# A change to a kernel

A Trainium2 kernel in raw Bass. Each change is traced through the code before it is run; then its result is given, and at the end why.

## The inputs

From the reference program:

~~~python
D_MODEL = 1024
BATCH = 1
SEQ = 512
DEPTH = 1
HEAD_DIM = 64
BLK = 128
NEG_INF = -1e30
SWA_WINDOW = 128
A_Q_HEADS = 4
A_KV_HEADS = 2
A_GROUP = A_Q_HEADS // A_KV_HEADS
A_COLS = (A_Q_HEADS + 2 * A_KV_HEADS) * HEAD_DIM
DILATED_PAIRS = ((128, 1), (512, 4), (2048, 16))
B_N_GROUPS = len(DILATED_PAIRS)
B_HEADS_PER_GROUP = 4
B_HEADS = B_N_GROUPS * B_HEADS_PER_GROUP
B_COLS = 3 * B_HEADS * HEAD_DIM
SEQ_ALIGN = BLK * max(d for _, d in DILATED_PAIRS)
C_HEADS = 8
C_NOPE = 64
C_ROPE = 32
C_V = 64
Q_LORA = 256
KV_LORA = 128
ROPE_THETA = 10000.0
C_COLS = Q_LORA + KV_LORA + C_ROPE
N_IN = A_COLS + B_COLS + C_COLS
D_MIX = A_Q_HEADS * HEAD_DIM + B_HEADS_PER_GROUP * HEAD_DIM + C_HEADS * C_V
N_BUCKETS = 32
MAX_DISTANCE = 2048
N_BIAS_HEADS = A_Q_HEADS + B_HEADS
N_GROUPS = 4
EXPERTS_PER_GROUP = 8
N_EXPERTS = N_GROUPS * EXPERTS_PER_GROUP
TOP_K = 2
D_EXPERT = 256
ROW_BLK = 256
DEEPNORM_ALPHA = (2 * DEPTH) ** 0.25
DEEPNORM_BETA = (8 * DEPTH) ** -0.25
def setup_inputs(seed=0):
    out = dict(first_inputs(seed))
    for name, value in second_inputs(seed + 1).items():
        if name != "x":
            out[name + "_2"] = value
    return out
def setup_inputs(seed=0):
    import zlib
    import numpy as np
    out = dict(_drawn_inputs(seed))
    spreads = {}
    factors = {'sinks': 8.0,
     'rel_bias': 3.714,
     'mla_q_norm': 7.32,
     'mla_kv_norm': 3.995,
     'b_route_group': 4.434,
     'b_route_expert': 3.605,
     'norm_cross_2': 8.0,
     'norm_mem_2': 8.0,
     'norm_ffn_2': 2.768,
     'ev_attn_qk_gain_2': 8.0,
     'ev_mlstm_gain_2': 5.754,
     'od_na_qk_gain_2': 8.0,
     'od_na_rpb_2': 7.076,
     'od_diff_qk_gain_2': 7.369,
     'od_diff_lambda_2': 3.546,
     'od_diff_gain_2': 7.238,
     'ca_qk_gain_2': 8.0}
    for name, (base, spread) in spreads.items():
        noise = np.random.default_rng([zlib.crc32(name.encode()), seed]).standard_normal(out[name].shape)
        drawn = base * np.exp(spread * noise) if base else spread * noise
        out[name] = jnp.asarray(drawn.astype(out[name].dtype))
    for name, factor in factors.items():
        out[name] = (out[name] * factor).astype(out[name].dtype)
    return out
~~~

## The kernel

This version passes the check below. Parts that the changes do not touch are left out, as marked.

~~~python
import math
import numpy as np
import concourse.bass as bass
from concourse import mybir
from contextlib import ExitStack
F32 = mybir.dt.float32
F32R = mybir.dt.float32r
U32 = mybir.dt.uint32
ALU = mybir.AluOpType
ACT = mybir.ActivationFunctionType
AX_X = mybir.AxisListType.X
P = 128
T, D = 512, 1024
NB, KD = T // P, D // P
HD = 64
NEG = -1e30
A_HEADS, A_KV = 4, 2
B_GROUPS, B_HEADS = 3, 4
# ... lines 19 to 21 left out
C_QK = C_NOPE + C_ROPE
# ... lines 23 to 26 left out
N_GROUPS, PER_GROUP = 4, 8
N_EXPERTS, D_EXPERT = N_GROUPS * PER_GROUP, 256
ROWS = 64
N_OVER = (2 * T - 1) // ROWS
N_SLOT_BLOCKS = N_EXPERTS + N_OVER
ALPHA = 2 ** 0.25
GRID_W, NA_ROWS, NA_COLS = 64, 8, 16
# ... lines 34 to 38 left out
MEM = 256
# ... lines 40 to 44 left out
def constant_tables():
# ... lines 46 to 51 left out
    half = np.eye(GRID_W, dtype=f)[::-1]
# ... lines 53 to 67 left out
    def blocks(a):
# ... lines 69 to 79 left out
    names, parts, at, offs = list(out), [], 0, {}
# ... lines 81 to 98 left out
    nb = T5_BUCKETS // 2
# ... lines 100 to 106 left out
def column_layout():
# ... lines 108 to 113 left out
    at, offs = 0, {}
# ... lines 115 to 121 left out
class Tally:
    def __init__(self, sem, step, marks):
        self.sem, self.step, self.marks, self.n = sem, step, marks, 0
    def up(self, *event):
        self.n += self.step
        if event:
            self.marks[event] = (self.sem, self.n)
        return self.sem, self.step
    def note(self, *event):
        self.marks[event] = (self.sem, self.n)
    def now(self):
        return self.sem, self.n
class Quiet:
    def value_load(self, *_, **__):
        return 1
# ... lines 137 to 142 left out
        self.hi, self.lo = hi, lo
class Banks:
    def __init__(self, tiles):
        self.tiles, self.at = tiles, {}
# ... lines 147 to 151 left out
        before, self.freed[b], self.at[key] = self.freed[b], freed, b
# ... lines 153 to 157 left out
    def of(self, *key):
        return self.tiles[self.at.get(key, 0)]
class Region:
    def __init__(self, nc, at, end):
        self.nc, self.at, self.end, self.top = nc, at, end, at
    def tile(self, name, shape, dt=F32):
        size = (int(np.prod(shape[1:])) * 4 + 31) // 32 * 32
        t = self.nc.alloc_sbuf_tensor_at(name, shape, dt, offset=self.at)
        self.at += size
        assert self.at <= self.end, (name, self.at, self.end)
        self.top = max(self.top, self.at)
        return t
    def rest(self):
        return Region(self.nc, self.at, self.end)
class Lane:
    def __init__(self, tag, tallies, gu, down, gathered, stored, banks):
# ... lines 174 to 181 stand in the diff
    with ctx:
        marks, counting, tallies_all = {}, [True], []
        def sem(name):
            return ctx.enter_context(nc.semaphore(name))
        def landing(name):
            return tally_of(sem(name + "_landed"), 16)
# ... lines 188 to 190 left out
        def after(*event):
            if counting[0]:
                return marks.get(event, (TENSOR.sem, 1))
            return marks[event]
        TENSOR, VECTOR, SCALAR, GPSIMD = (tally_of(sem(n + "_done"), 1) for n in ("pe", "dve", "act", "pool"))
        W_IN = [landing(f"raw{i}") for i in range(N_RAW)]
        X_IN, CONST0, CONST1, COLS_IN, ROWS_IN = (landing(n) for n in ("x", "const0", "const1", "cols", "rows"))
        HOT_IN, TAB_IN, HOT2_IN, TAB2_IN, GB_IN, MEM_IN = (landing(n) for n in ("hot", "tab", "hot2", "tab2", "gb", "mem"))
        VECTORS = landing("vectors")
        COPIES = [landing(f"copies{i}") for i in range(4)]
# ... lines 201 to 207 stand in the diff
        main_banks = [ctx.enter_context(nc.psum_tensor(f"bank{i}", [P, 512], F32)) for i in range(8)]
        banks = Banks(main_banks)
        lanes = []
        for tag in ("first", "over"):
# ... lines 212 to 218 stand in the diff
                              Banks(main_banks) if lanes else banks))
        over_left = sem("over_left")
        FIRST, OVER = lanes
        lo_end, hi_end = (nc.sbuf_base + 31) // 32 * 32, nc.sbuf_usable_end // 32 * 32
        kept = Region(nc, lo_end, hi_end)
        n_const = max(a + w for a, w in OFF.values())
        n_col = max(a + w for a, w in COL.values())
        const = kept.tile("const", [P, n_const])
        cols = kept.tile("cols", [P, n_col])
# ... lines 228 to 239 stand in the diff
        hT = Halves(kept.tile("hT_hi", [P, KD, T], F32R), kept.tile("hT_lo", [P, KD, T], F32R))
        w_at = kept.at
        raws = [kept.tile(f"raw{i}", [P, RAW]) for i in range(N_RAW)]
        halves = [Halves(kept.tile(f"w_hi{i}", [P, RAW], F32R), kept.tile(f"w_lo{i}", [P, RAW], F32R)) for i in range(2)]
        stage_at = kept.at
        def region(at=None):
            return Region(nc, stage_at if at is None else at, hi_end)
        def con(name):
            a, w = OFF[name]
            return const[:, a:a + w]
# ... lines 250 to 255 left out
        ident = con("ident")
        n_first = OFF["ident"][1]
        def own(e, tally):
            if tally.n:
                e.wait_ge(*tally.now())
            return e
        def take(pe, key, *freed, hold=False, pool=banks):
            tile, before = pool.next(key, freed, hold)
            for event in before:
                pe.wait_ge(*after(*event))
            return tile
        def product(pe, dst, pairs, *event, tally=TENSOR):
            for i, (w, m) in enumerate(pairs):
                ins = pe.matmul(dst, w, m, start=(i == 0), stop=(i == len(pairs) - 1))
            ins.then_inc(*tally.up(*event))
# ... lines 271 to 279 left out
        def meet(e, stage):
            for name in ENGINES:
                e.wait_ge(*after("end", stage, name))
        stream, linear, split_early = [], {}, {}
        def plan(stage, *tasks, pooled=False, early=0):
            linear[stage] = []
            split_early[stage] = early
            for t, task in enumerate(tasks):
                kt, width = task["kt"], task["width"]
                nk = kt if kt * width <= RAW else RAW // width
# ... lines 290 to 299 left out
        def load(sp, i):
# ... lines 301 to 303 left out
            t, k0, nk = p["task"], p["k0"], p["nk"]
            place = raw[:, 0:nk * t["width"]].rearrange("p (k n) -> p k n", k=nk)
            for d, w, c0, n in t["cols"]:
                src = w.rearrange("(k p) n -> p k n", p=P)[:, k0:k0 + nk, c0:c0 + n]
# ... lines 308 to 333 left out
        def tensor_linear(pe, stage, inT):
            for i, t, k0, nk in linear[stage]:
# ... lines 336 to 341 left out
                for o, (form, *at) in enumerate(job["outs"]):
                    for k in range(nk):
                        c, first, last = k0 + k, k0 + k == 0, k0 + k == job["kt"] - 1
                        if form == "tok":
                            tok, at_c = slice(at[0] * P, (at[0] + 1) * P), slice(at[1], at[1] + at[2])
                            ins = product3(pe, accs[o][:, 0:at[2]], (inT.hi[:, c, tok], inT.lo[:, c, tok]),
                                           (whi[:, k, at_c], wlo[:, k, at_c]), first, last)
                        else:
                            at_c = slice(at[0], at[0] + P)
                            ins = product3(pe, accs[o][:, 0:at[1]], (whi[:, k, at_c], wlo[:, k, at_c]),
# ... lines 352 to 381 left out
        def scalar_out(a, stage, t, o, dst, scale=None):
            a.wait_ge(*after(stage, "sum", t, o))
            src = banks.of(stage, t, o)[:, 0:dst.shape[-1]]
# ... lines 385 to 388 left out
        def vector_out(v, stage, t, o, dst, scale=None):
            v.wait_ge(*after(stage, "sum", t, o))
            src = banks.of(stage, t, o)[:, 0:dst.shape[-1]]
# ... lines 392 to 395 left out
        def tensor_turn(pe, stage, kt, src, nb=NB):
            for k in range(kt):
                bank = take(pe, (stage, "turned", k), (stage, "lo", k))
                for b in range(nb):
                    ins = pe.transpose(bank[:, b * P:(b + 1) * P], src(b, k), ident)
# ... lines 401 to 415 left out
                    v.tensor_tensor(lo, bank, hi, ALU.subtract).then_inc(*VECTOR.up(stage, "lo", k))
                else:
                    v.scalar_tensor_tensor(lo, bank, gain(k), hi, ALU.mult, ALU.subtract).then_inc(*VECTOR.up(stage, "lo", k))
# ... lines 419 to 480 left out
        def scalar_stack(a, stage, heads, hi, gain=None):
# ... lines 482 to 489 left out
                v.scalar_tensor_tensor(low, banks.of(stage, "turned", h)[HD:, :], 1.0 if gain is None else gain[HD:, :],
                                       low.bitcast(F32), ALU.mult, ALU.subtract).then_inc(*VECTOR.up(stage, "lo", h))
        def vector_stack_keys(v, stage, heads, hi, lo, gain=None):
            for h in heads:
                v.wait_ge(*after(stage, "hi", h))
                v.scalar_tensor_tensor(lo(h), banks.of(stage, "turned", h)[:, :], 1.0 if gain is None else gain,
                                       hi(h).bitcast(F32), ALU.mult, ALU.subtract).then_inc(*VECTOR.up(stage, "lo", h))
# ... lines 497 to 693 left out
        mem = region()
# ... lines 695 to 705 left out
        copies = nc.dram_tensor("bias_copies", (BIAS_HEADS, P, NREL), F32, kind="Internal").ap()
# ... lines 707 to 845 left out
        mem = for_b
        qB = mem.tile("qB", [P, B_GROUPS * B_HEADS, T])
# ... lines 848 to 854 left out
        for n in range(NB):
            k0 = max(n - 1, 0)
            w, far = (n + 1 - k0) * P, (n + 1) * P
            for h in range(B_HEADS):
                sc, bi, vs = [], [], []
                for g_ in range(B_GROUPS):
# ... lines 861 to 863 left out
                    bi.append(bias0[:, h, 256 - w:256] if g_ == 0 else biasB[:, 4 * (g_ - 1) + h, 512 - far:512])
                    vs += [vB[g_][:, b, h * HD:(h + 1) * HD] for b in range(b0, n + 1)]
# ... lines 866 to 876 stand in the diff
            for t in range(5):
                for o in range(4):
                    pe.wait_ge(*after("B", "out", t, o))
            pe.wait_ge(*after("B", "zero"))
# ... lines 881 to 888 left out
        def scalar_b(a):
            def empty(a, t, o):
                if o == 0 and t < B_GROUPS:
                    scalar_queries(a, "B", t, o, *queries_b(t, o))
                elif o % 2 == 0:
                    scalar_out(a, "B", t, o, empty_b(t, o))
            scalar_linear(a, "B", empty)
            scalar_attend(a, attB, lambda a, i: scalar_biased(a, attB, i), follows="C")
            end("B", "act")
            meet(a, "B")
        def vector_b(v):
            def empty(v, t, o):
                if o == 1 and t < B_GROUPS:
                    vector_queries(v, "B", t, o, *queries_b(t, o))
                elif o % 2 == 1:
                    vector_out(v, "B", t, o, empty_b(t, o))
            vector_linear(v, "B", empty)
            v.wait_ge(*after("bias 0"))
            v.wait_ge(*after("bias B"))
            vector_attend(v, attB, lambda v, i: vector_biased(v, attB, i, biases_b[i]),
                          lambda v, n: vector_head_out(v, attB, n, invB, y[:, n, 256:512], HD), follows="C")
            end("B", "dve")
            meet(v, "B")
        mem = region()
        lat = mem.tile("lat", [P, NB, C_COLS])
        latT = mem.tile("latT", [P, 3, T])
        qC = mem.tile("qC", [P, C_HEADS, T])
        kC = mem.tile("kC", [P, C_HEADS, T])
# ... lines 917 to 943 left out
        def tensor_c(pe):
            tensor_linear(pe, "C", hT)
            pe.wait_ge(*after("C", "lat", NB - 1, 1))
            for k in range(3):
                bank = take(pe, ("C", "turned", k), ("C", "latT", k))
                for b in range(NB):
                    ins = pe.transpose(bank[:, b * P:(b + 1) * P], lat[:, b, k * P:(k + 1) * P], ident)
# ... lines 951 to 955 left out
            for b in range(NB):
# ... lines 957 to 964 left out
                for side, src in enumerate((q_tok[b % 2], k_tok[b % 2])):
                    for h0 in (0, 4):
                        bank = take(pe, ("C", "head", b, side, h0), ("C", "headT", b, side, h0))
                        for h in range(4):
                            ins = pe.transpose(bank[0:C_QK, h * P:(h + 1) * P], src[:, h0 + h, :], ident)
# ... lines 970 to 1071 left out
        mem = region()
# ... lines 1073 to 1077 left out
        def gpsimd_o(g):
            meet(g, "C")
            g.dma_start(gb1[:, :, :].rearrange("p a d -> p (a d)"), LN[:, 0:2 * D].to_broadcast([P, 2 * D])).then_inc(*GB_IN.up("gb1"))
        def tensor_o(pe):
            tensor_turn(pe, "yO", KD, y_block)
            pe.wait_ge(*after("yO", "lo", KD - 1))
            tensor_linear(pe, "O", hT)
# ... lines 1085 to 1090 left out
        def vector_o(v):
            vector_turn(v, "yO", KD, hT)
            def empty(v, t, o):
                half = slice(t * 512, (t + 1) * 512)
                v.wait_ge(*after("O", "sum", t, o))
                v.scalar_tensor_tensor(r1[:, o, half], x[:, o, half], ALPHA, banks.of("O", t, o)[:, :], ALU.mult, ALU.add,
                                       accum_out=sums1[:, o, t:t + 1]).then_inc(*VECTOR.up("O", "out", t, o))
            vector_linear(v, "O", empty)
            v.wait_ge(*after("gb1"))
# ... lines 1100 to 1111 stand in the diff
        em = mem.tile("em", [P, NB, NG, PER_GROUP])
        picked = mem.tile("picked", [P, 2, NB, NE])
        grp = mem.tile("grp", [P, NB, NG])
# ... lines 1115 to 1119 left out
        both = mem.tile("both", [P, NB, NE])
        per_e = mem.tile("per_e", [P, 6, NE])
        pair = mem.tile("pair", [P, NE, NE])
# ... lines 1123 to 1174 stand in the diff
            pe.wait_ge(*after("wr lo"))
            pe.wait_ge(*after("route", "lo", KD - 1))
            for b in range(NB):
                bank = take(pe, ("route", b), ("lg", b))
                blk = slice(b * P, (b + 1) * P)
                for k in range(KD):
                    ins = product3(pe, bank[:, 0:NG + NE], (hT.hi[:, k, blk], hT.lo[:, k, blk]),
                                   (wr.hi[:, k, :], wr.lo[:, k, :]), k == 0, k == KD - 1)
                ins.then_inc(*TENSOR.up("route", "sum", b))
            rank = take(pe, ("rank",), ("ranked",))
            total = take(pe, ("total",), ("counted",))
            pe.wait_ge(*after("both"))
            for b in range(NB):
# ... lines 1188 to 1197 stand in the diff
            scalar_turn(a, "route", KD, hT)
            a.wait_ge(*after("wr in"))
            a.copy(wr.hi[:, :, :], wr_raw[:, :, :]).then_inc(*SCALAR.up("wr hi"))
# ... lines 1201 to 1207 left out
        def vector_pick(v, dst, vals, n, best):
# ... lines 1209 to 1211 left out
            own(v, VECTOR).tensor_scalar(c, c, -1e4, 1e4, ALU.mult, ALU.add).then_inc(*VECTOR.up())
            own(v, VECTOR).tensor_tensor(c, c, iota[:, 0:n].unsqueeze(1).to_broadcast([P, NB, n]), ALU.add).then_inc(*VECTOR.up())
            own(v, VECTOR).tensor_reduce(least[:, :], c, AX_X, ALU.min).then_inc(*VECTOR.up())
# ... lines 1215 to 1221 stand in the diff
                            ALU.subtract).then_inc(*VECTOR.up("wr lo"))
            bias = rows[:, ROW_LAYOUT["b_group"][0]:ROW_LAYOUT["b_group"][0] + NG + NE]
            for b in range(NB):
                v.wait_ge(*after("route", "sum", b))
                v.tensor_tensor(lg[:, b, :], banks.of("route", b)[:, 0:NG + NE], bias, ALU.add).then_inc(*VECTOR.up("lg", b))
            vector_pick(v, grp[:, :, :], lg[:, :, 0:NG], NG, top[:, 0, :])
            own(v, VECTOR).tensor_tensor(eg[:, :, :], lg[:, :, 0:NG], last(top[:, 0, :], NG), ALU.subtract).then_inc(*VECTOR.up("eg"))
# ... lines 1229 to 1232 left out
            v.tensor_tensor(em[:, :, :, :], lg[:, :, NG:].rearrange("p b (g e) -> p b g e", g=NG),
                            grp[:, :, :].unsqueeze(3).to_broadcast(wide), ALU.mult).then_inc(*VECTOR.up())
            own(v, VECTOR).tensor_scalar(grp[:, :, :], grp[:, :, :], -1.0, -NEG, ALU.add, ALU.mult).then_inc(*VECTOR.up())
            own(v, VECTOR).tensor_tensor(em[:, :, :, :], em[:, :, :, :],
                                         grp[:, :, :].unsqueeze(3).to_broadcast(wide), ALU.add).then_inc(*VECTOR.up())
# ... lines 1238 to 1256 left out
            v.tensor_tensor(pair[:, :, :], iota.unsqueeze(1).to_broadcast(square),
                            iota.unsqueeze(2).to_broadcast(square), ALU.is_lt).then_inc(*VECTOR.up())
# ... lines 1259 to 1266 left out
            own(v, VECTOR).tensor_scalar(over_e[:, :], over_f[:, :], float(NE - 1), None, ALU.min).then_inc(*VECTOR.up())
            v.tensor_copy(over_n[:, :], last_row[:, NE - 1:NE]).then_inc(*VECTOR.up("over"))
            v.tensor_scalar(home, iota, float(ROWS), None, ALU.mult).then_inc(*VECTOR.up())
            v.tensor_scalar(away, first_row, float(ROWS), float((NE - 1) * ROWS), ALU.mult, ALU.add).then_inc(*VECTOR.up())
            own(v, VECTOR).tensor_tensor(away, away, home, ALU.subtract).then_inc(*VECTOR.up())
            ranks = banks.of("rank")[:, 0:NB * NE].rearrange("p (b e) -> p b e", b=NB)
            c = cand[:, :, :]
            own(v, VECTOR).tensor_scalar(c, ranks, float(ROWS), None, ALU.is_ge).then_inc(*VECTOR.up())
            own(v, VECTOR).tensor_tensor(c, c, away.unsqueeze(1).to_broadcast([P, NB, NE]), ALU.mult).then_inc(*VECTOR.up())
            own(v, VECTOR).tensor_tensor(c, c, ranks, ALU.add).then_inc(*VECTOR.up("ranked"))
            own(v, VECTOR).tensor_tensor(c, c, home.unsqueeze(1).to_broadcast([P, NB, NE]), ALU.add).then_inc(*VECTOR.up())
            for i in range(2):
# ... lines 1279 to 1396 stand in the diff
                e.wait_ge(*after(z.tag, "end", t.sem.name))
        def end_lane(z, t):
# ... lines 1399 to 1405 stand in the diff
            with pe.If(used != 0):
                meet_lane(pe, FIRST)
                tensor_experts(pe, OVER)
# ... lines 1409 to 1424 left out
        def vector_moe(v):
# ... lines 1426 to 1429 left out
            with v.If(used != 0):
                meet_lane(v, FIRST)
                vector_experts(v, OVER)
                end_lane(OVER, OVER.V)
                meet_lane(v, OVER)
            v.nop().then_inc(over_left, 1)
# ... lines 1436 to 1456 stand in the diff
        mem = region()
        r2 = mem.tile("r2", [P, NB, D])
# ... lines 1459 to 1462 left out
        def gpsimd_combine(g):
            g.dma_start(gb2[:, :, :].rearrange("p a d -> p (a d)"), LN[:, 2 * D:4 * D].to_broadcast([P, 2 * D])).then_inc(
                *GB_IN.up("gb2"))
            for b in range(NB):
                for c in range(2):
                    i = c * NB + b
                    g.indirect_dma_start((rows0 if c else y)[:, b, :], None, y_dram,
                                         bass.IndirectOffsetOnAxis(dest[:, i:i + 1], 0)).then_inc(*PICK[i].up("picked", i))
# ... lines 1471 to 1508 left out
        mem = region()
# ... lines 1510 to 1612 left out
        mem = region()
# ... lines 1614 to 1934 left out
        FFN = [Ffn(l) for l in range(2)]
# ... lines 1936 to 2308 left out
        for tally in tallies_all:
# ... lines 2310 to 2330 left out
def arrange(inputs):
# ... lines 2332 to 2356 left out
    pad = PAD_C - (2 * NA_COLS - 1)
    rpb = np.pad(a["od_na_rpb_2"][0], ((0, 0), (0, 0), (pad // 2, pad // 2)))
# ... lines 2359 to 2371 stand in the diff
    }
    for l in range(2):
# ... lines 2374 to 2387 left out
~~~

## The check

Each version is built for the chip and then run in the instruction-level simulator with its race detector on. The run must end, and the outputs must be finite and agree with the reference within bounds. A version can fail by a data race, a semaphore race, a deadlock, NaN or inf, wrong values, a read of memory that it has not written, or a refusal by the build. The simulator fills memory that was never written with NaN and refuses most reads of bytes that still belong to an earlier tile. The race detector takes semaphore waits and drains, with what follows from them, as order. Queue order serves between TensorE's matmuls and transposes, except in the row-tile case below; on another engine it does not order a compute instruction's write after an earlier compute instruction's read, whatever the distance. It also counts as data races, when nothing orders them, two engines on one PSUM bank and 32-partition quadrant, reads included; two matmuls from different row tiles of one tiling mode into one bank and quadrant; and two Pool instructions in which different Q7 cores both read or both write the same 16 partitions, the cores being counted from each operand's start partition. A wait on an engine's compute instruction covers its earlier compute instructions. Most reads of SBUF or PSUM bytes last written under another tensor's name are refused, padding included.

## Change 1, to the kernel above

~~~diff
--- before.py
+++ after.py
@@ -174,8 +174,7 @@
         self.tag, (self.T, self.V, self.S, self.G) = tag, tallies
         self.gu, self.down, self.gathered, self.stored, self.banks = gu, down, gathered, stored, banks
 RAW, N_RAW = 2048, 2
-N_GU = N_DOWN = 4
-N_XG, AHEAD, N_YO = 5, 4, 3
+N_RING, N_DOWN, N_HI, N_XG, N_YO = 5, 4, 3, 3, 3
 KV = "k"
 def build(nc, I, OFF, COL, out):
     ctx = ExitStack()
@@ -201,7 +200,7 @@
         BIAS_A, BIAS_0, BIAS_B, T5_VECTORS = (landing(n) for n in ("bias_a", "bias_0", "bias_b", "t5_vectors"))
         T5_COPIES = landing("t5_copies")
         NEAR_IN, T5_IN = ([landing(f"{n}{i}") for i in range(2)] for n in ("near", "t5_"))
-        WR_IN, X_OUT, CLEAR, LIST_IN, REST = (landing(n) for n in ("w_route", "tokens", "cleared", "listed", "rest"))
+        WR_IN, CLEAR = landing("w_route"), landing("cleared")
         SCATTER = [landing(f"scattered{i}") for i in range(8)]
         PICK = [landing(f"picked{i}") for i in range(8)]
         OUT = landing("out")
@@ -212,7 +211,7 @@
             tallies = (TENSOR, VECTOR, SCALAR, GPSIMD)
             if lanes:
                 tallies = [tally_of(sem(f"over_{n}_done"), 1) for n in ("pe", "dve", "act", "pool")]
-            lanes.append(Lane(tag, tallies, [landing(f"{tag}_gate_up{i}") for i in range(N_GU)],
+            lanes.append(Lane(tag, tallies, [landing(f"{tag}_gate_up{i}") for i in range(2 * N_RING)],
                               [landing(f"{tag}_down{i}") for i in range(N_DOWN)],
                               [landing(f"{tag}_xg{i}") for i in range(N_XG)],
                               [landing(f"{tag}_yo{i}") for i in range(N_YO)],
@@ -228,12 +227,12 @@
         rows = kept.tile("rows", [P, N_ROW])
         ones = kept.tile("ones", [P, P])
         x = kept.tile("x", [P, NB, D])
+        y_at = kept.at
         y = kept.tile("y", [P, NB, D])
         gate = kept.tile("gate", [P, 2, NB])
         dest = kept.tile("dest", [P, 2 * NB], U32)
         over_e = kept.tile("over_e", [P, N_OVER], U32)
         over_n = kept.tile("over_n", [P, 1], U32)
-        token_u = kept.tile("token_u", [ROWS, N_SLOT_BLOCKS], U32)
         root = kept.tile("root", [P, 2, 48])
         gates_of = kept.tile("gates_of", [P, NB, 16])
         hT_at = kept.at
@@ -866,11 +865,20 @@
                 jobs.append(dict(scores=sc, v=vs, place=(h * HD, HD)))
                 biases_b.append(bi)
         attB = Attention("B", jobs, probB, turnedB, B_HEADS, stB)
+        x_dram = nc.dram_tensor("rows_in", (N_SLOT_BLOCKS * ROWS, D), F32, kind="Internal").ap()
+        y_dram = nc.dram_tensor("rows_out", (N_SLOT_BLOCKS * ROWS, D), F32, kind="Internal").ap()
         def gpsimd_b(g):
             meet(g, "A")
             pairs = qB.rearrange("p (i two) t -> p i two t", two=2)
             g.memset(pairs[HD:, :, 0, :], 0.0).then_inc(*GPSIMD.up())
             g.memset(pairs[0:HD, :, 1, :], 0.0).then_inc(*GPSIMD.up("B", "zero"))
+            own(g, GPSIMD)
+            g.wait_ge(*after("B", "out", 4, 3))
+            nothing = qB[HD:, 0, :].unsqueeze(1)
+            for rows_of, nb in ((x_dram, N_SLOT_BLOCKS), (y_dram[N_EXPERTS * ROWS:, :], N_OVER)):
+                g.dma_start(rows_of.rearrange("(p b) (h d) -> p (b h) d", p=HD, d=T),
+                            nothing.to_broadcast([HD, nb * D // T, T])).then_inc(*CLEAR.up("cleared"))
+            g.wait_ge(*after("cleared"))
             end("B", "pool")
         def tensor_b(pe):
             tensor_linear(pe, "B", hT)
@@ -1100,12 +1108,26 @@
             vector_norm(v, "n1", r1, sums1[:, :, :], stage1[:, 0:NB], stage1[:, NB:2 * NB], gb1[:, 0, :], gb1[:, 1, :])
             end("O", "dve")
         NE, NG = N_EXPERTS, N_GROUPS
-        x_dram = nc.dram_tensor("tokens", (T, D), F32, kind="Internal").ap()
-        token_of = nc.dram_tensor("token_of_row", (N_SLOT_BLOCKS * ROWS, 1), F32, kind="Internal").ap()
-        y_dram = nc.dram_tensor("expert_rows", (N_SLOT_BLOCKS * ROWS, D), F32, kind="Internal").ap()
+        GU, DOWN = KD * 2 * D_EXPERT, 2 * D
         mem = region(w_at)
-        gu_tiles = [mem.tile(f"gate_up{i}", [P, KD * 2 * D_EXPERT]) for i in range(N_GU)]
-        down_tiles = [mem.tile(f"down{i}", [P, 2 * D]) for i in range(N_DOWN)]
+        ring_at = [w_at + i * GU * 4 for i in range(N_RING)]
+        gu_raw = [region(at).tile(f"gate_up{i}", [P, GU]) for i, at in enumerate(ring_at)]
+        gu_lo = [region(at).tile(f"gate_up_lo{i}", [P, GU], F32R) for i, at in enumerate(ring_at)]
+        mem = region(w_at + N_RING * GU * 4)
+        down_tiles = [mem.tile(f"down{i}", [P, DOWN]) for i in range(N_DOWN)]
+        gu_hi = [mem.tile(f"gate_up_hi{i}", [P, GU // 2], F32R) for i in range(N_HI - 1)]
+        mem = region(hT_at)
+        xg = [mem.tile(f"xg{i}", [ROWS, D]) for i in range(N_XG)]
+        xgT = [mem.tile(f"xgT{i}", [P, KD, 2, ROWS], F32R) for i in range(2)]
+        gsum = mem.tile("gsum", [ROWS, 2 * D_EXPERT])
+        hid = mem.tile("hid", [ROWS, D_EXPERT])
+        hidT = [mem.tile(f"hidT{i}", [P, 2 * ROWS]) for i in range(2)]
+        gu_hi.append(mem.tile(f"gate_up_hi{N_HI - 1}", [P, GU // 2], F32R))
+        assert mem.at <= w_at
+        mem = region(y_at)
+        yo = [mem.tile(f"yo{i}", [ROWS, D]) for i in range(N_YO)]
+        gu_low = mem.tile("gu_low", [ROWS, 2 * D_EXPERT])
+        mem = region(y_at)
         wr_raw = mem.tile("wr_raw", [P, KD, NG + NE])
         wr = Halves(mem.tile("wr_hi", [P, KD, NG + NE], F32R), mem.tile("wr_lo", [P, KD, NG + NE], F32R))
         lg = mem.tile("lg", [P, NB, NG + NE])
@@ -1123,52 +1145,60 @@
         over = mem.tile("over", [P, N_OVER, NE])
         over_f = mem.tile("over_f", [P, N_OVER])
         dest_f = mem.tile("dest_f", [P, 2, NB])
-        zrow = mem.tile("zrow", [N_SLOT_BLOCKS, ROWS])
-        back = mem.tile("back", [N_SLOT_BLOCKS, ROWS])
+        assert mem.at <= y_at + NB * D * 4
         iota = con("iota")
-        def expert_source(w, e):
-            return w[e].rearrange("o (k p) n -> p (o k) n", p=P)
-        def sync_expert(sp, lane, j, e):
-            gu = gu_tiles[j % N_GU].rearrange("p (k n) -> p k n", k=KD)
-            down = down_tiles[j % N_DOWN].rearrange("p (k n) -> p k n", k=2)
-            if j - N_GU >= lane.blocks[0]:
-                sp.wait_ge(*after(lane.tag, "gu read", j - N_GU))
-            sp.dma_start(gu[:, :, 0:D_EXPERT], expert_source(I["w_gate"], e)).then_inc(*lane.gu[j % N_GU].up())
-            sp.dma_start(gu[:, :, D_EXPERT:], expert_source(I["w_up"], e)).then_inc(*lane.gu[j % N_GU].up(lane.tag, "gu in", j))
-            if j - N_GU >= lane.blocks[0]:
-                sp.wait_ge(*after(lane.tag, "down read", j - N_GU))
-            sp.dma_start(down, expert_source(I["w_down"], e)).then_inc(*lane.down[j % N_DOWN].up(lane.tag, "down in", j))
+        def sync_gate_up(sp, z, j, e):
+            for h in range(2):
+                c = slice(h * GU // 2, (h + 1) * GU // 2)
+                src = I["w_experts"][e, h].rearrange("o p n -> p (o n)")
+                sp.dma_start(gu_raw[j % N_RING][:, c], src).then_inc(*z.gu[j % N_RING * 2 + h].up(z.tag, "gu in", j, h))
+        def sync_down(sp, z, j, e):
+            src = I["w_experts"][e, 2].rearrange("o p n -> p (o n)")
+            sp.dma_start(down_tiles[j % N_DOWN][:, :], src).then_inc(*z.down[j % N_DOWN].up(z.tag, "down in", j))
+        def sync_rows(sp, z, j):
+            if j - N_XG >= z.blocks[0]:
+                sp.wait_ge(*after(z.tag, "xg read", j - N_XG))
+            sp.dma_start(xg[j % N_XG][:, :], x_dram[j * ROWS:(j + 1) * ROWS, :]).then_inc(*z.gathered[j % N_XG].up(z.tag, "gathered", j))
+        def sync_experts(sp, z, expert):
+            for j in z.blocks:
+                if j + N_RING <= z.blocks[-1]:
+                    e = expert(j + N_RING)
+                    sp.wait_ge(*after(z.tag, "gu read", j, 1))
+                    sync_gate_up(sp, z, j + N_RING, e)
+                if j + N_DOWN <= z.blocks[-1]:
+                    e = expert(j + N_DOWN)
+                    sp.wait_ge(*after(z.tag, "down read", j))
+                    sync_down(sp, z, j + N_DOWN, e)
+                if j + N_XG <= z.blocks[-1]:
+                    sync_rows(sp, z, j + N_XG)
+                for half in range(2):
+                    sp.wait_ge(*after(z.tag, "yo", j, half))
+                sp.dma_start(y_dram[j * ROWS:(j + 1) * ROWS, :], yo[j % N_YO][:, :]).then_inc(
+                    *z.stored[j % N_YO].up(z.tag, "stored", j))
+            for i in range(N_YO):
+                sp.wait_ge(*z.stored[i].now())
         def sync_route(sp):
-            meet(sp, "O")
+            sp.wait_ge(*after("yO", "turned", KD - 1))
             sp.dma_start(wr_raw[:, :, :], I["w_route"].rearrange("(k p) n -> p k n", p=P)).then_inc(*WR_IN.up("wr in"))
-            for j in range(NE):
-                sync_expert(sp, FIRST, j, slice(j, j + 1))
+            sp.wait_ge(*after("end", "O", "pe"))
+            for j in range(N_RING):
+                if j == 2:
+                    meet(sp, "O")
+                sync_gate_up(sp, FIRST, j, slice(j, j + 1))
+            for j in range(N_DOWN):
+                sync_down(sp, FIRST, j, slice(j, j + 1))
+            for i in range(2 * NB):
+                sp.wait_ge(*after("scattered", i))
+            for j in range(N_XG):
+                sync_rows(sp, FIRST, j)
         def gpsimd_route(g):
             end("O", "pool")
-            meet(g, "O")
-            g.dma_start(x_dram.rearrange("(b p) d -> p b d", p=P), x[:, :, :]).then_inc(*X_OUT.up("x out"))
-            g.wait_ge(*after("zrow"))
-            g.dma_start(token_of.rearrange("(b p) o -> b (p o)", p=ROWS), zrow[:, :]).then_inc(*CLEAR.up("cleared"))
-            rest = y_dram[NE * ROWS:, :]
-            for r0 in range(0, N_OVER * ROWS, T):
-                nb = min(NB, (N_OVER * ROWS - r0) // P)
-                g.dma_start(rest[r0:r0 + nb * P, :].rearrange("(b p) d -> p b d", p=P), x[:, 0:nb, :]).then_inc(*REST.up())
-                left = min(T, N_OVER * ROWS - r0) - nb * P
-                if left:
-                    g.dma_start(rest[r0 + nb * P:r0 + nb * P + left, :], x[0:left, 0, :]).then_inc(*REST.up())
-            REST.note("rest out")
             g.wait_ge(*after("cleared"))
             g.wait_ge(*after("dest"))
             for i in range(2 * NB):
-                g.indirect_dma_start(token_of, bass.IndirectOffsetOnAxis(dest[:, i:i + 1], 0),
-                                     con("token")[:, i % NB:i % NB + 1], None).then_inc(*SCATTER[i].up("scattered", i))
-            for i in range(2 * NB):
-                g.wait_ge(*after("scattered", i))
-            g.dma_start(back[:, :], token_of.rearrange("(b p) o -> b (p o)", p=ROWS)).then_inc(*LIST_IN.up("listed"))
+                g.indirect_dma_start(x_dram, bass.IndirectOffsetOnAxis(dest[:, i:i + 1], 0),
+                                     x[:, i % NB, :], None).then_inc(*SCATTER[i].up("scattered", i))
             end("route", "pool")
-            g.wait_ge(*after("tokens"))
-            g.wait_ge(*after("x out"))
-            g.wait_ge(*after("rest out"))
         def tensor_route(pe):
             meet(pe, "O")
             tensor_turn(pe, "route", KD, x_block)
@@ -1188,10 +1218,6 @@
                 product(pe, rank[:, b * NE:(b + 1) * NE],
                         [(con("before"), both[:, b, :])] + [(ones[:, :], both[:, m, :]) for m in range(b)], "rank", b)
             product(pe, total[:, 0:NE], [(ones[:, :], both[:, m, :]) for m in range(NB)], "total")
-            bank = take(pe, ("list",), ("tokens",))
-            pe.wait_ge(*after("listed"))
-            pe.transpose(bank[0:ROWS, 0:N_SLOT_BLOCKS], back[:, :],
-                         ident[0:N_SLOT_BLOCKS, 0:N_SLOT_BLOCKS]).then_inc(*TENSOR.up("list"))
             end("route", "pe")
         def scalar_route(a):
             meet(a, "O")
@@ -1215,7 +1241,6 @@
             own(v, VECTOR).tensor_tensor(dst, c, last(least[:, :], n), ALU.is_equal).then_inc(*VECTOR.up())
         def vector_route(v):
             meet(v, "O")
-            v.memset(zrow[:, :], 0.0).then_inc(*VECTOR.up("zrow"))
             vector_turn(v, "route", KD, hT)
             v.wait_ge(*after("wr hi"))
             v.tensor_tensor(wr.lo[:, :, :], wr_raw[:, :, :], wr.hi[:, :, :].bitcast(F32),
@@ -1279,118 +1304,144 @@
                 own(v, VECTOR).tensor_tensor(both[:, :, :], c, picked[:, i], ALU.mult).then_inc(*VECTOR.up())
                 own(v, VECTOR).tensor_reduce(dest_f[:, i, :], both[:, :, :], AX_X, ALU.add).then_inc(*VECTOR.up())
             own(v, VECTOR).tensor_copy(dest[:, :], dest_f[:, :, :].rearrange("p c b -> p (c b)")).then_inc(*VECTOR.up("dest"))
-            v.wait_ge(*after("list"))
-            v.tensor_copy(token_u[:, :], banks.of("list")[0:ROWS, 0:N_SLOT_BLOCKS]).then_inc(*VECTOR.up("tokens"))
             end("route", "dve")
-        mem = region(hT_at)
-        xg = [mem.tile(f"xg{i}", [ROWS, D]) for i in range(3)]
-        xgT = [mem.tile(f"xgT{i}", [P, KD * ROWS]) for i in range(2)]
-        yo = [mem.tile(f"yo{i}", [ROWS, D]) for i in range(N_YO)]
-        sg = mem.tile("sg", [ROWS, D_EXPERT])
-        hid = [mem.tile(f"hid{i}", [ROWS, D_EXPERT]) for i in range(2)]
-        hidT = [mem.tile(f"hidT{i}", [P, 2 * ROWS]) for i in range(2)]
-        assert mem.at <= w_at
-        mem = Region(nc, w_at + 24 * 4096, hi_end)
-        mem.at += (12 * 1024)
-        xg += [mem.tile(f"xg{i}", [ROWS, D]) for i in range(3, N_XG)]
-        def gather(g, z, j):
-            if j - N_XG >= z.blocks[0]:
-                g.wait_ge(*after(z.tag, "xg read", j - N_XG))
-            g.indirect_dma_start(xg[j % N_XG][:, :], None, x_dram, bass.IndirectOffsetOnAxis(token_u[:, j:j + 1], 0)).then_inc(
-                *z.gathered[j % N_XG].up(z.tag, "gathered", j))
-        def gpsimd_experts(g, z):
-            for j in z.blocks[0:AHEAD]:
-                gather(g, z, j)
-            for j in z.blocks:
-                if j + AHEAD <= z.blocks[-1]:
-                    gather(g, z, j + AHEAD)
-                if j > z.blocks[0]:
-                    gpsimd_store(g, z, j - 1)
-            gpsimd_store(g, z, z.blocks[-1])
-            for i in range(N_YO):
-                g.wait_ge(*z.stored[i].now())
-        def gpsimd_store(g, z, j):
-            g.wait_ge(*after(z.tag, "yo", j, 0))
-            g.wait_ge(*after(z.tag, "yo", j, 1))
-            g.dma_start(y_dram[j * ROWS:(j + 1) * ROWS, :], yo[j % N_YO][:, :]).then_inc(*z.stored[j % N_YO].up(z.tag, "stored", j))
-        def tensor_rows(pe, z, j, name, src, n, *ready):
-            bank = take(pe, (z.tag, name, j), (z.tag, name + "T", j), pool=z.banks)
-            pe.wait_ge(*after(z.tag, *ready))
-            for k in range(n):
-                ins = pe.transpose(bank[:, k * ROWS:(k + 1) * ROWS], src[:, k * P:(k + 1) * P], ident[0:ROWS, 0:ROWS])
-            ins.then_inc(*z.T.up(z.tag, name, j))
         def tensor_xg(pe, z, j):
-            tensor_rows(pe, z, j, "xg read", xg[j % N_XG], KD, "gathered", j)
+            bank = take(pe, (z.tag, "xg", j), (z.tag, "xg lo", j), pool=z.banks)
+            pe.wait_ge(*after(z.tag, "gathered", j))
+            for k in range(KD):
+                ins = pe.transpose(bank[:, k * ROWS:(k + 1) * ROWS], xg[j % N_XG][:, k * P:(k + 1) * P], ident[0:ROWS, 0:ROWS])
+            ins.then_inc(*z.T.up(z.tag, "xg read", j))
+        def tensor_hid(pe, z, j):
+            bank = take(pe, (z.tag, "hid", j), (z.tag, "hidT", j), pool=z.banks)
+            pe.wait_ge(*after(z.tag, "hid", j))
+            for k in range(2):
+                ins = pe.transpose(bank[:, k * ROWS:(k + 1) * ROWS], hid[:, k * P:(k + 1) * P], ident[0:ROWS, 0:ROWS])
+            ins.then_inc(*z.T.up(z.tag, "hid read", j))
+        def tensor_gate_up(pe, z, j):
+            bank = take(pe, (z.tag, "gu", j), (z.tag, "gsum", j), pool=z.banks)
+            pe.wait_ge(*after(z.tag, "xg lo", j))
+            nk = KD // 2
+            for h in range(2):
+                pe.wait_ge(*after(z.tag, "gu lo", j, h))
+                lo = gu_lo[j % N_RING][:, h * GU // 2:(h + 1) * GU // 2].rearrange("p (k n) -> p k n", k=nk)
+                hi = gu_hi[(2 * j + h) % N_HI][:, :].rearrange("p (k n) -> p k n", k=nk)
+                for k in range(nk):
+                    rows_of = xgT[j % 2][:, h * nk + k].rearrange("p a r -> p (a r)")
+                    pe.matmul(bank[:, :], rows_of, hi[:, k, :], start=(h + k == 0), stop=False)
+                    ins = pe.matmul(bank[:, :], rows_of, lo[:, k, :], start=False, stop=(h == 1 and k == nk - 1))
+                ins.then_inc(*z.T.up(z.tag, "gu read", j, h))
         def tensor_down(pe, z, j):
             w = down_tiles[j % N_DOWN].rearrange("p (k n) -> p k n", k=2)
             for half in range(2):
                 c = slice(half * 512, (half + 1) * 512)
                 bank = take(pe, (z.tag, "y", j, half), (z.tag, "yo", j, half), pool=z.banks)
                 pe.wait_ge(*after(z.tag, "down in", j))
-                pe.wait_ge(*after(z.tag, "hid readT", j))
+                pe.wait_ge(*after(z.tag, "hidT", j))
                 product(pe, bank[0:ROWS, :], [(hidT[j % 2][:, k * ROWS:(k + 1) * ROWS], w[:, k, c]) for k in range(2)],
                         z.tag, "y", j, half, tally=z.T)
             z.T.note(z.tag, "down read", j)
         def tensor_experts(pe, z):
             first, end_ = z.blocks[0], z.blocks[-1]
             tensor_xg(pe, z, first)
+            tensor_gate_up(pe, z, first)
+            tensor_xg(pe, z, first + 1)
             for j in z.blocks:
-                w = gu_tiles[j % N_GU].rearrange("p (k n) -> p k n", k=KD)
-                bank = take(pe, (z.tag, "gu", j), (z.tag, "hid", j), pool=z.banks)
-                pe.wait_ge(*after(z.tag, "gu in", j))
-                pe.wait_ge(*after(z.tag, "xg readT", j))
-                product(pe, bank[0:ROWS, :], [(xgT[j % 2][:, k * ROWS:(k + 1) * ROWS], w[:, k, :]) for k in range(KD)],
-                        z.tag, "gu read", j, tally=z.T)
                 if j < end_:
-                    tensor_xg(pe, z, j + 1)
-                if j > first:
-                    tensor_down(pe, z, j - 1)
-                tensor_rows(pe, z, j, "hid read", hid[j % 2], 2, "hid", j)
-            tensor_down(pe, z, end_)
+                    tensor_gate_up(pe, z, j + 1)
+                tensor_hid(pe, z, j)
+                if j + 2 <= end_:
+                    tensor_xg(pe, z, j + 2)
+                tensor_down(pe, z, j)
+        def scalar_halves(a, z, j):
+            for h in range(2):
+                a.wait_ge(*after(z.tag, "gu in", j, h))
+                if 2 * j + h - N_HI >= 2 * z.blocks[0]:
+                    a.wait_ge(*after(z.tag, "gu read", *divmod(2 * j + h - N_HI, 2)))
+                a.copy(gu_hi[(2 * j + h) % N_HI][:, :], gu_raw[j % N_RING][:, h * GU // 2:(h + 1) * GU // 2]).then_inc(
+                    *z.S.up(z.tag, "gu hi", j, h))
+        def vector_halves(v, z, j):
+            for h in range(2):
+                c = slice(h * GU // 2, (h + 1) * GU // 2)
+                v.wait_ge(*after(z.tag, "gu hi", j, h))
+                v.tensor_tensor(gu_lo[j % N_RING][:, c], gu_raw[j % N_RING][:, c], gu_hi[(2 * j + h) % N_HI][:, :].bitcast(F32),
+                                ALU.subtract).then_inc(*z.V.up(z.tag, "gu lo", j, h))
+        def rows_turned(z, j):
+            return z.banks.of(z.tag, "xg", j)[:, :].rearrange("p (k r) -> p k r", k=KD)
         def scalar_experts(a, z):
             first, end_ = z.blocks[0], z.blocks[-1]
             def turned(j):
                 a.wait_ge(*after(z.tag, "xg read", j))
                 if j - 2 >= first:
-                    a.wait_ge(*after(z.tag, "gu read", j - 2))
-                a.copy(xgT[j % 2][:, :], z.banks.of(z.tag, "xg read", j)[:, :]).then_inc(*z.S.up(z.tag, "xg readT", j))
-            def rows_out(j):
+                    a.wait_ge(*after(z.tag, "gu read", j - 2, 1))
+                a.copy(xgT[j % 2][:, :, 0, :], rows_turned(z, j)).then_inc(*z.S.up(z.tag, "xg hi", j))
+            def low_rows(j):
+                a.wait_ge(*after(z.tag, "gu read", j, 1))
+                if j > first:
+                    a.wait_ge(*after(z.tag, "gsum", j - 1))
+                a.copy(gu_low[:, :], z.banks.of(z.tag, "gu", j)[ROWS:, :]).then_inc(*z.S.up(z.tag, "gu low", j))
+            def silu(j):
+                a.wait_ge(*after(z.tag, "gsum", j))
+                gate_of = gsum[:, 0:D_EXPERT]
+                a.activation(gate_of, gate_of, ACT.Silu).then_inc(*z.S.up(z.tag, "silu", j))
+            scalar_halves(a, z, first)
+            turned(first)
+            scalar_halves(a, z, first + 1)
+            low_rows(first)
+            turned(first + 1)
+            silu(first)
+            for j in z.blocks:
+                if j + 2 <= end_:
+                    scalar_halves(a, z, j + 2)
+                a.wait_ge(*after(z.tag, "hid read", j))
+                if j - 2 >= first:
+                    a.wait_ge(*after(z.tag, "y", j - 2, 1))
+                a.copy(hidT[j % 2][:, :], z.banks.of(z.tag, "hid", j)[:, 0:2 * ROWS]).then_inc(*z.S.up(z.tag, "hidT", j))
+                if j < end_:
+                    low_rows(j + 1)
+                if j + 2 <= end_:
+                    turned(j + 2)
+                if j < end_:
+                    silu(j + 1)
                 a.wait_ge(*after(z.tag, "y", j, 0))
                 if j - N_YO >= first:
                     a.wait_ge(*after(z.tag, "stored", j - N_YO))
                 a.copy(yo[j % N_YO][:, 0:512], z.banks.of(z.tag, "y", j, 0)[0:ROWS, :]).then_inc(*z.S.up(z.tag, "yo", j, 0))
-            turned(first)
-            for j in z.blocks:
-                a.wait_ge(*after(z.tag, "gu read", j))
-                if j > first:
-                    a.wait_ge(*after(z.tag, "hid", j - 1))
-                a.activation(sg[:, :], z.banks.of(z.tag, "gu", j)[0:ROWS, 0:D_EXPERT], ACT.Silu).then_inc(*z.S.up(z.tag, "sg", j))
-                if j < end_:
-                    turned(j + 1)
-                if j > first:
-                    rows_out(j - 1)
-            rows_out(end_)
         def vector_experts(v, z):
             first, end_ = z.blocks[0], z.blocks[-1]
-            def rows_out(j):
+            def turned(j):
+                v.wait_ge(*after(z.tag, "xg hi", j))
+                if j - 2 >= first:
+                    v.wait_ge(*after(z.tag, "gu read", j - 2, 1))
+                v.tensor_tensor(xgT[j % 2][:, :, 1, :], rows_turned(z, j), xgT[j % 2][:, :, 0, :].bitcast(F32),
+                                ALU.subtract).then_inc(*z.V.up(z.tag, "xg lo", j))
+            def sums(j):
+                v.wait_ge(*after(z.tag, "gu low", j))
+                bank = z.banks.of(z.tag, "gu", j)
+                own(v, z.V).tensor_tensor(gsum[:, :], bank[0:ROWS, :], gu_low[:, :], ALU.add).then_inc(*z.V.up(z.tag, "gsum", j))
+            def hidden_rows(j):
+                v.wait_ge(*after(z.tag, "silu", j))
+                if j > first:
+                    v.wait_ge(*after(z.tag, "hid read", j - 1))
+                v.tensor_tensor(hid[:, :], gsum[:, 0:D_EXPERT], gsum[:, D_EXPERT:], ALU.mult).then_inc(*z.V.up(z.tag, "hid", j))
+            vector_halves(v, z, first)
+            turned(first)
+            vector_halves(v, z, first + 1)
+            sums(first)
+            turned(first + 1)
+            hidden_rows(first)
+            for j in z.blocks:
+                if j + 2 <= end_:
+                    vector_halves(v, z, j + 2)
+                if j < end_:
+                    sums(j + 1)
+                if j + 2 <= end_:
+                    turned(j + 2)
+                if j < end_:
+                    hidden_rows(j + 1)
                 v.wait_ge(*after(z.tag, "y", j, 1))
                 if j - N_YO >= first:
                     v.wait_ge(*after(z.tag, "stored", j - N_YO))
                 v.tensor_copy(yo[j % N_YO][:, 512:], z.banks.of(z.tag, "y", j, 1)[0:ROWS, :]).then_inc(*z.V.up(z.tag, "yo", j, 1))
-            for j in z.blocks:
-                v.wait_ge(*after(z.tag, "sg", j))
-                if j - 2 >= first:
-                    v.wait_ge(*after(z.tag, "hid read", j - 2))
-                v.tensor_tensor(hid[j % 2][:, :], sg[:, :], z.banks.of(z.tag, "gu", j)[0:ROWS, D_EXPERT:],
-                                ALU.mult).then_inc(*z.V.up(z.tag, "hid", j))
-                if j > first:
-                    rows_out(j - 1)
-                v.wait_ge(*after(z.tag, "hid read", j))
-                if j - 2 >= first:
-                    v.wait_ge(*after(z.tag, "y", j - 2, 1))
-                v.tensor_copy(hidT[j % 2][:, :], z.banks.of(z.tag, "hid read", j)[:, 0:2 * ROWS]).then_inc(
-                    *z.V.up(z.tag, "hid readT", j))
-            rows_out(end_)
         FIRST.blocks, OVER.blocks = list(range(NE)), list(range(NE, N_SLOT_BLOCKS))
         def meet_lane(e, z):
             for t in (z.T, z.V, z.S):
@@ -1399,7 +1450,6 @@
             t.note(z.tag, "end", t.sem.name)
         def tensor_moe(pe):
             meet(pe, "route")
-            pe.wait_ge(*after("tokens"))
             tensor_experts(pe, FIRST)
             end_lane(FIRST, TENSOR)
             used = pe.value_load(over_n[0:1, 0:1], min_val=0, max_val=N_OVER)
@@ -1436,21 +1486,26 @@
             v.wait_ge(over_left, 5)
         def gpsimd_moe(g):
             meet(g, "route")
-            gpsimd_experts(g, FIRST)
             used = g.value_load(over_n[0:1, 0:1], min_val=0, max_val=N_OVER)
             with g.If(used != 0):
-                meet_lane(g, FIRST)
-                gpsimd_experts(g, OVER)
                 meet_lane(g, OVER)
             g.nop().then_inc(over_left, 1)
             g.wait_ge(over_left, 5)
         def sync_moe(sp):
+            sync_experts(sp, FIRST, lambda j: slice(j, j + 1))
             meet_lane(sp, FIRST)
             used = sp.value_load(over_n[0:1, 0:1], min_val=0, max_val=N_OVER)
             with sp.If(used != 0):
-                for j in OVER.blocks:
-                    e = sp.value_load(over_e[0:1, j - NE:j - NE + 1], min_val=0, max_val=NE - 1)
-                    sync_expert(sp, OVER, j, bass.DynSlice(e, 1))
+                def expert(j):
+                    return bass.DynSlice(sp.value_load(over_e[0:1, j - NE:j - NE + 1], min_val=0, max_val=NE - 1), 1)
+                for j in OVER.blocks[0:N_RING]:
+                    e = expert(j)
+                    sync_gate_up(sp, OVER, j, e)
+                    if j - NE < N_DOWN:
+                        sync_down(sp, OVER, j, e)
+                for j in OVER.blocks[0:N_XG]:
+                    sync_rows(sp, OVER, j)
+                sync_experts(sp, OVER, expert)
                 meet_lane(sp, OVER)
             sp.nop().then_inc(over_left, 1)
             sp.wait_ge(over_left, 5)
@@ -2359,13 +2414,17 @@
     at = np.arange(GRID_W)
     near = np.stack([rpb[:, 1 - r:1 - r + NA_X][:, :, at[None] - at[:, None] + GRID_W - 1] for r in range(2)])
     near = near.transpose(0, 3, 1, 2, 4).reshape(P, rpb.shape[0], NA_X * GRID_W)
+    n_e = a["w_expert_gate"].shape[1]
+    gate_up = np.concatenate([a["w_expert_gate"][0], a["w_expert_up"][0]], 2).reshape(n_e, 2, KD // 2, P, -1)
+    down = a["w_expert_down"][0].reshape(n_e, 1, 2, P, -1)
+    experts = np.concatenate([w.transpose(0, 1, 3, 2, 4).reshape(n_e, -1, P, RAW) for w in (gate_up, down)], 1)
     m = {
         "tables": tables, "hot": hot, "hot2": hot2, "columns": columns, "rows": rows,
         "ln_rows": np.concatenate([a[k].ravel() for k in ("ln1_g", "ln1_b", "ln2_g", "ln2_b")])[None],
         "x": a["x"][0], "w_in": a["w_in"][0], "w_out": a["w_out"][0], "rel_bias": a["rel_bias"],
         "w_uq": a["w_uq"][0], "w_ukv": a["w_ukv"][0],
         "w_route": np.concatenate([a["w_route_group"][0], a["w_route_expert"][0].transpose(1, 0, 2).reshape(D, -1)], 1),
-        "w_gate": a["w_expert_gate"][0], "w_up": a["w_expert_up"][0], "w_down": a["w_expert_down"][0],
+        "w_experts": experts,
         "mem": a["mem_2"][0], "t5": a["t5_table_2"], "near": near,
         "ev_w_in": a["ev_w_in_2"][0], "ev_w_out": a["ev_w_out_2"][0],
         "od_w_in": a["od_w_in_2"][0], "od_w_out": a["od_w_out_2"][0],
~~~

### Trace

1. Hunks in order.
- Constants: N_RING=5, N_DOWN=4, N_HI=N_XG=N_YO=3.
- Semaphores: X_OUT, LIST_IN and REST go; each lane gets 10 gate_up (was 4) and 3 xg (was 5).
- Kept tiles: `y_at` is recorded and `token_u` goes.
- gpsimd_b: zeros are sent from `qB` to `x_dram` and to the tail of `y_dram`.
- Tiles: ring at w_at, rows in hT's bytes, router tiles and `yo` in y's bytes.
- Loads: SP now fetches weights and rows and stores results.
- Route: Pool scatters `x` rows straight into `x_dram`; the list transpose goes.
- Experts: gate/up becomes a split F32R product over 128 stationary columns.
- MoE drivers and host packing (`w_experts`) change.

2. Clearing shapes. N_OVER = 1023//64 = 15 and N_SLOT_BLOCKS = 47. `x_dram` has 3008 rows: p=64, b=47, h=2, so the destination is [64,94,512]. The source is [64, 47*1024//512 = 94, 512]. The tail is [64,30,512]. Destination elements are unique and a repeated source is allowed. Head 0's upper half was zeroed by the first memset, and `own(g, GPSIMD)` waits for it before the DMA. Both DMAs share CLEAR, but the only target is 32, their full sum.

3. Is the DMA read of `qB` ordered before stage C reuses those bytes? Pool executes `g.wait_ge(*after("cleared"))`, then `end("B", "pool")`. The body of `end` is left out; it receives no engine, so it may merely note GPSIMD's count, which the memsets already reached. In that case `meet(..., "B")` does not itself cover the DMA. `for_b`'s offset and stage C's Pool work are also left out. A later Pool increment feeding the writers of qC would cover the read. The printed lines neither close this nor show a conflicting write, so it stays the main risk.

4. Space in hT: 32768 bytes. xg 3*4096=12288; xgT 2*4096 gives 20480; gsum 2048 gives 22528; hid 1024 gives 23552; hidT 2*512 gives 24576; the third gu_hi 8192 gives 32768. The assertion `mem.at <= w_at` holds exactly. In y's 16384 bytes, yo and gu_low take 14336. The router sum there includes hidden tiles. From w_at the ring takes 80 KiB, down 32 KiB and two gu_hi 16 KiB: 128 KiB. The old layout reached 96+12+8 = 116 KiB. The base and limit are not printed, so this total cannot be formed.

5. Early loads. `wr_raw` lands in y's bytes after `("yO","turned",KD-1)`, when PE has read y. Ring slots 0 and 1 cover bytes 0 to 32 KiB, raws and the first halves; SP waits for `end O pe`, whose matmuls consumed both splits. Slots 2 to 4 reach stage tiles and come after `meet(sp, "O")`. Router tiles are written by DVE and ACT after their own meet O.

6. Scatter. gpsimd_route lost `meet(g,"O")`. It waits for `dest`, a DVE increment issued after `meet(v,"O")`, so x is final. It waits for CLEAR before overwriting cleared rows. Each scatter has its own semaphore, and SP waits for all eight before sync_rows. Those xg writes hit hT: `dest` follows lg, which follows every "route sum", so PE's hT reads are done. Untouched rows hold zero, not NaN.

7. Ring, first trips. ACT makes hi halves 0,1 (block 0) and 2,3 (block 1). Half 3 reuses slot 0 after `gu read` (0,0). PE can finish block 0 with lo (0,0),(0,1) and xg lo 0, all produced earlier, so no cycle arises. Half 5 waits for (1,0), which needs lo(1,0) and xg lo 1, both already ahead in DVE order. At j=0 ACT then waits for hid read 0; DVE issued hid 0 before its loop, and PE runs gu 1 and then hid 0. low_rows(1), gsum 1 and silu 1 follow in matching order.

8. A middle trip and the last. At j=10 SP waits for gu read (10,1) and refills slot 0 with 15; PE waited for both lo halves, so ACT and DVE reads of the raw bytes are covered. The subtraction writes gate_up_lo at the same offsets as its in0, and PE reads only that name. The next raw read follows DMA on that half's own semaphore. At j=31 no refill, sums or turn occurs; PE issues hid and down, and ACT and DVE drain yo.

9. Banks: five takes per trip. gu j+1 gets the bank of xg j, hid j that of y0(j-2), xg j+2 that of y1(j-2), y0(j) that of gu j, and y1(j) that of hid j-1. Each freeing instruction precedes the consumer in its queue. ACT reads partitions 64..127 of gu, then DVE waits `gu low` and reads 0..63; gsum frees the bank. For xg, DVE waits `xg hi`, so the two readers never share the bank at once.

10. Does DVE overwrite gsum while its own earlier read is open? `sums` uses `own(v, z.V)`, which waits for hidden_rows and everything before. gu_low rewriting waits for gsum j-1, hid for hid read j-1, hidT for y(j-2,1), and xgT for gu read(j-2,1).

11. Arithmetic. Stationary [128, 2*64] gives bank rows 0..63 = xhi*(whi+wlo) and 64..127 = xlo*(whi+wlo); their sum is the full product. start is set only at h+k=0. Only one gsum operand comes from PSUM. Host packing is (32,2,128,4,512) reshaped to (32,2,128,2048) and (32,1,128,2048) for down, matching k = h*4+k and k of 2.

12. Lane change. OVER's yo(32) uses slot 2, last stored at 29. ACT meets only T, V and S of FIRST, yet its data hangs on OVER loads that SP issues after waiting for every FIRST store. `over_left` still gets five increments, and SP's follows the stored waits, so combine's reads of `y_dram` and writes of y are ordered. Removed waits on "tokens", "x out" and "rest out" were for copies that no longer exist.

13. Weighing. No fault is certain on the printed lines. The ring, banks, aliases and arithmetic close. The riskiest new access is the zeroing DMA's read of `qB`; the closing line offered is Pool's wait for `cleared` before `end("B","pool")`, whose reach to other engines is unseen. A data race there is the leading alternative, with a space or semaphore refusal behind it. The forecast is a pass with moderate confidence.

Verdict before the run: it passes the check (chance of passing: 64 in 100).

### Result

The version failed with a data race.

~~~text
RaceCondition: Single-core race (core 0)
WRITE(qC_100) without proper synchronization with prior op READ(qB_89) that updates cleared_landed to 16, but this WRITE only waited on cleared_landed >= 0. The prior op is SDMA packets on SWDGE queue 0 (qPoolDynamic) engines 0,1,2,3,4,5,6,7,8,9,10,11,12,13,14,15 (#18 on engine 0).
Prior Instruction I-22234 :  PL DMACopy wait:S[dve_done]>=102 out=[dt.float32@rows_in_set:[[512, 6016], [1, 1], [1, 512]]] in=[dt.float32@qB_89_set+393216:[[6144, 64], [0, 94], [1, 512]]] queue=qPoolDynamic mode=Copy oob_is_err=True cce_op=AluOpType.bypass single_packet=False ant_dge_precooked=False  update:S[cleared_landed]+=16
Current Instruction I-14186 : DVE TensorCopy wait:S[pe_done]>=229 out=[dt.float32@qC_100_set+2048:[[4096, 96], [512, 4], [1, 128]]] in=[dt.float32@bank7_set:[[512, 96], [1, 512]]]  update:S[dve_done]++1
~~~

## Trying a fix

Step 3 found this: the clearing DMA (I-22234) reads `qB_89`, while DVE's `qC_100` write (I-14186) waited on `cleared_landed` only for 0. A Pool increment after `wait_ge(*after("cleared"))` and before `end("B", "pool")` lets every engine's `meet` carry that wait.

~~~diff
--- before.py
+++ after.py
@@ -880,4 +880,5 @@
                             nothing.to_broadcast([HD, nb * D // T, T])).then_inc(*CLEAR.up("cleared"))
             g.wait_ge(*after("cleared"))
+            g.nop().then_inc(*GPSIMD.up("B", "cleared"))
             end("B", "pool")
         def tensor_b(pe):
~~~

The new count rises only after both clearing DMAs have landed, and `end("B", "pool")` likely notes it, so `meet(v, "B")` orders the `qC` writes behind the reads. The memsets were already waited for, and the clears need nothing from stage C, so no cycle arises. The remaining risk is a different body of `end`, or a later fault in the route or expert stages, which this race may have hidden. Chance of passing: 77 in 100.

The patched version passed the check.

The run confirms that a Pool increment after `g.wait_ge(*after("cleared"))` orders the stage C writes, and that no later fault was hidden; the patched version was not run on a chip. The cause stated flatly what rests on the left-out body of `end`; the forecast rightly said likely. This cures the fault. It gives up overlap: engines that `meet` stage B now also await both clears. No second place needs mending.

## Why change 1 failed

The deciding rule is the check's: semaphore waits and drains, with what follows from them, give order. Pool's own wait raises nothing for others. Before the change `gpsimd_b` issued only memsets, whose counts `meet` carried.

The Trainium skill's PSUM page warns that a trailing nop does not signal an engine instruction's completion. Here the nop follows the wait for both full DMA counts, and `own(g, GPSIMD)` had already covered the memsets, so its count is sound.

The hole exists on a chip too: Pool's wait stalls only Pool. The harm is less certain. The DMA only reads, so `qC` stays intact, and scatters and stores later overwrite the rows that `dest` selects. A late read would likely put finite query values into unused rows.

The trace in hindsight. Step 3 reached the exact place and even the reason, that `end` "may merely note GPSIMD's count". It then let an imagined "later Pool increment feeding the writers of qC" keep the pass alive. Step 13 called Pool's wait "the closing line offered", though a wait raises no semaphore. The patched version supplies the missing increment.

Printed code pointed the other way. `end` receives a stage and a name only; `gpsimd_route` calls `end("O", "pool")` before anything else; and `end_lane` records with `t.note`. The last printed GPSIMD increment in `gpsimd_b` belongs to the second memset, before the DMA. The printed lines of `scalar_b` and `vector_b` show no wait for "cleared". `lat`, `latT` and `qC` come from a fresh `region()`, so reuse of stage B's bytes was to be expected.

The recounts in steps 2, 4, 7, 8 and 9 hold. Step 5 misplaces ring slot 2: bytes 32 to 48 KiB hold the second pair of weight halves, and only slots 3 and 4 reach stage tiles. The slip is harmless, because slot 2 is loaded after `meet(sp, "O")` as well.

To carry over. When a DMA that reads a stage's tile is added before a stage barrier, check that its landing reaches every engine that rewrites those bytes. A wait on the issuing engine passes nothing on unless the others wait on something that engine raises afterwards; waiting on the DMA's semaphore themselves serves too.
